# A change to a kernel

A Trainium2 kernel in Tile. Each change is traced through the code before it is run; then its result is given, and at the end why.

## The inputs

From the reference program:

~~~python
D_MODEL = 1024
BATCH = 1
SEQ = 1024
DEPTH = 1
CHUNK = 64
PLE_DIM = 256
N_MIXERS = 3
LN_EPS = 1e-5
DEEPNORM_ALPHA = (2 * DEPTH) ** 0.25
DEEPNORM_BETA = (8 * DEPTH) ** -0.25
A_HEADS = 4
A_DK = D_MODEL // 8
A_DV = D_MODEL // 4
A_CONV = 4
B_HEADS = 4
B_DK = D_MODEL // 8
B_DV = D_MODEL // 4
B_RANK = 16
B_TAU = 16.0
C_EXPAND = 128
C_HEADS = D_MODEL // C_EXPAND
C_DV = D_MODEL // C_HEADS
N_EXPERTS = 16
N_GROUPS = 4
EXPERTS_PER_GROUP = N_EXPERTS // N_GROUPS
TOP_K = 2
D_EXPERT = D_MODEL // 2
N_A = (DEPTH + N_MIXERS - 1) // N_MIXERS
N_B = (DEPTH + N_MIXERS - 2) // N_MIXERS
N_C = DEPTH // N_MIXERS
A_PROJ = 2 * A_HEADS * A_DK + 2 * A_HEADS * A_DV + 2 * A_HEADS
B_PROJ = 2 * B_HEADS * B_DK + 2 * B_HEADS * B_DV + B_RANK
C_PROJ = 2 * C_HEADS * C_EXPAND + 2 * C_HEADS * C_DV
kernel_name = 'hybrid_mlstm_gla_hgrn2_moe_trunk'
~~~

The reference program's inputs, by name, type and shape:

~~~text
x: float32 [1, 1024, 1024]
p: float32 [1, 1, 1024, 256]
ln1_g: float32 [1, 1024]
ln1_b: float32 [1, 1024]
ln2_g: float32 [1, 1024]
ln2_b: float32 [1, 1024]
mlstm_w_in: float32 [1, 1024, 3080]
mlstm_conv: float32 [1, 4, 1024]
mlstm_gate_b: float32 [1, 8]
mlstm_norm_g: float32 [1, 1024]
mlstm_w_out: float32 [1, 1024, 1024]
gla_w_in: float32 [0, 1024, 3088]
gla_w_a2: float32 [0, 16, 512]
gla_b_a: float32 [0, 512]
gla_norm_g: float32 [0, 1024]
gla_w_out: float32 [0, 1024, 1024]
hgrn_w_in: float32 [0, 1024, 4096]
hgrn_lb: float32 [1, 1024]
hgrn_norm_g: float32 [0, 1024]
hgrn_w_out: float32 [0, 1024, 1024]
router_w: float32 [1024, 16]
router_b: float32 [16]
exp_w_gate: float32 [1, 16, 1024, 512]
exp_w_up: float32 [1, 16, 1024, 512]
exp_w_down: float32 [1, 16, 512, 1024]
ple_w_proj: float32 [1, 256, 1024]
ple_w_gate: float32 [1, 1024, 1024]
~~~

## The kernel

This version passes the check below. Parts that the changes do not touch are left out, as marked.

~~~python
import math
from contextlib import ExitStack
from functools import partial
from itertools import islice
import numpy as np
import concourse.bacc as bacc
import concourse.bass as bass
import concourse.tile as tile
from concourse import mybir
from concourse.bass_utils import run_bass_kernel_spmd
F32 = mybir.dt.float32
F32R = mybir.dt.float32r
BF = mybir.dt.bfloat16
I32 = mybir.dt.int32
AF = mybir.ActivationFunctionType
ALU = mybir.AluOpType
AX = mybir.AxisListType
PSUM = bass.MemoryType.PSUM
DRAM = bass.MemoryType.DRAM
T = 1024
D = 1024
NT = T // 128
ND = D // 128
H = 4
DK = 128
DV = 256
NE = 16
DE = 512
NF = DE // 128
PLE = 256
EPS = 1e-5
ALPHA = 2.0 ** 0.25
KSCALE = DK ** -0.5
BIG = 1.0e38
NMINI = 8
OVER = 128 * NE + 64 * NMINI
NOVER = 16
ORDER = [r for p in zip(range(NMINI), range(NMINI, NE)) for r in p] + list(range(NE - NMINI, NMINI))
EARLY = 6
def trunk(ctx, tc, io, out):
    nc = tc.nc
    V, S, G, PE, SP = nc.vector, nc.scalar, nc.gpsimd, nc.tensor, nc.sync
    def pool(name, bufs=1, **kw):
        return tc.tile_pool(name=name, bufs=bufs, **kw)
    def f32(ap):
        return ap.bitcast(F32)
    def split(hi, lo, src, eng=None):
        S.activation(hi, src, AF.Copy)
        (eng or V).tensor_tensor(lo, src, f32(hi), op=ALU.subtract)
    def product(ps, terms, start=True, stop=True):
        n = len(terms)
        for i, (a, b) in enumerate(terms):
            PE.matmul(ps, a, b, start=start and i == 0, stop=stop and i == n - 1)
    const = ctx.enter_context(pool("const"))
    dram = ctx.enter_context(tc.tile_pool(name="dram", bufs=1, space=DRAM))
    num_d = dram.tile([NT, 128, H, DV], F32, name="num_d")
    sig_d = dram.tile([NT, 128, H, DV], F32, name="sig_d")
    row_d = dram.tile([2, H, T], F32, name="row_d")
    x1_d = dram.tile([T, D], F32, name="x1_d")
    y_d = dram.tile([OVER + 128 * NOVER, D], F32, name="y_d")
    cm = const.tile([128, 3, 128], F32, name="cm")
    ident, tri, mpos = cm[:, 0], cm[:, 1], cm[:, 2]
    identr = const.tile([128, 128], F32R, name="identr")
    onec = const.tile([128, 4], F32, name="onec")
    epsc = const.tile([128, 1], F32, name="epsc")
    epsa = const.tile([128, 1], F32, name="epsa")
    SPC = const.tile([128, H, NT, 4], F32, name="spc")
    den, ssq, hs, flo = (SPC[:, :, :, i] for i in range(4))
    rt = const
    slot = rt.tile([128, 2, NT], I32, name="slot")
    wtk = rt.tile([128, 2, NT], F32, name="wtk")
    tab = rt.tile([128, 2, NE], I32, name="tab")
    slf = rt.tile([128, 2, NT], F32, name="slf")
    rid = rt.tile([128, NE], I32, name="rid")
    trips = rt.tile([128, 1], I32, name="trips")
    obase = rt.tile([128, NE], F32, name="obase")
    oend = rt.tile([128, NE], F32, name="oend")
    c16 = rt.tile([128, 3, NE], F32, name="c16")
    io16, io16r, keyb = c16[:, 0], c16[:, 1], c16[:, 2]
    val0 = rt.tile([128, NT], F32, name="val0")
    slots1 = rt.tile([128, 192], BF, name="slots1")
    tokid = rt.tile([128, NT, 2], BF, name="tokid")
    pcol = rt.tile([128, 1], F32, name="pcol")
    trb = rt.tile([128, 2, 128], BF, name="trb")
    rb = rt.tile([128, NE], F32, name="rb")
    LG = rt.tile([128, NT, NE], F32, name="LG")
    cur = rt.tile([128, 2], F32, name="cur")
    skip = rt.tile([128, 1], F32, name="skip")
    SC = rt.tile([128, NT, NE], F32, name="SC")
    OH = rt.tile([128, 2, NT, NE], F32, name="OH")
    AB = rt.tile([128, NE, NT], BF, name="AB")
    RS = rt.tile([128, NE, NT], BF, name="RS")
    def routing_constants(p):
        s192 = p.tile([128, 1056], F32, name="s192", tag="wr", bufs=3)[:, :192]
        tk0 = p.tile([128, 1056], F32, name="tk0", tag="wr", bufs=3)[:, :2 * NT].rearrange("p (c i) -> p c i", c=NT)
# ... lines 96 to 108 left out
    with ExitStack() as pa:
# ... lines 110 to 117 left out
        sel = rp.tile([128, NT, 128], F32, name="sel", tag="wb", bufs=2)[:H, :H]
        taps = rp.tile([128, 2 * H, 4], F32, name="taps", bufs=1)
        gbias = rp.tile([128, 2 * H], F32, name="gbias", bufs=1)
        XH = [xpool.tile([128, ND, 512], F32R, name=f"xh{i}") for i in range(2)]
        XL = [xpool.tile([128, ND, 512], F32R, name=f"xl{i}") for i in range(2)]
        def load_x(half, k2):
            raw = rp.tile([128, T], F32, name="xr", tag="qk", bufs=4)
            halves = [raw[:, :512], raw[:, 512:]] if half == k2 == 0 else [raw]
            n = T // len(halves)
            for i, r in enumerate(halves):
                SP.dma_start(r, io["xt"][half, k2][:, n * i:n * i + n])
            for k in (2 * k2, 2 * k2 + 1):
                split(XH[half][:, k], XL[half][:, k], raw[:, 512 * (k % 2):512 * (k % 2) + 512])
        def load_w(src, n):
            raw, hi, lo = w_tiles(n)
            SP.dma_start(raw, src)
            split(hi, lo, raw)
            return hi, lo
        def w_tiles(n):
            return [wpool.tile([128, 1056], dt, name=f"w{i}", tag=f"w{i}", bufs=b)[:, :n]
                    for i, dt, b in (("r", F32, 3), ("h", F32R, 4), ("l", F32R, 4))]
# ... lines 139 to 154 left out
        QK = {}
        def qk_units(*us, first=False, between=lambda: None):
            w, z = {}, {}
            both = first_load() if first else [load_w(io["wqk"][u], ND * 128) for u in us]
            for u, hl in zip(us, both):
                w[u] = [p.rearrange("p (k c) -> p k c", k=ND) for p in hl]
                z[u] = rp.tile([128, T + 3], F32, name="z")
                G.memset(z[u][:, 0:3], 0.0)
            for half in range(2):
                if half:
                    between()
                ps = {u: pmm.tile([128, 512], F32, name="mm") for u in us}
# ... lines 167 to 175 left out
            for u in us:
                a = rp.tile([128, T], F32, name="qk", tag="qk", bufs=4)
# ... lines 178 to 183 left out
        def vo_weights(src, n):
            w = [load_w(src[:, 4 * i:4 * i + 4], 4 * n) for i in range(2)]
            return [[t.rearrange("p (k c) -> p k c", k=4) for t in p] for p in w]
        def vo_product(ps, w, t):
            half, o = divmod(t, 4)
            for k in range(ND):
                wh, wl = w[k // 4]
                xh = XH[half][:, k, 128 * o:128 * o + 128]
                xl = XL[half][:, k, 128 * o:128 * o + 128]
                product(ps, [(xh, wh[:, k % 4]), (xh, wl[:, k % 4]), (xl, wh[:, k % 4])],
                        k == 0, k == ND - 1)
        VH, VL = {}, {}
        zg = rp.tile([128, NT, 2 * H], F32, name="zg", bufs=1)
        def v_unit(h):
            n = 264 if h == 0 else 256
            w = vo_weights(io["wv0"] if h == 0 else io["wv"][h - 1], n)
            for t in range(NT):
                ps = pmm.tile([128, 512], F32, name="mm")
                vo_product(ps[:, :n], w, t)
                vh = rp.tile([128, 258], F32R, name="vh", bufs=9)
                vl = rp.tile([128, 258], F32R, name="vl", bufs=9)
# ... lines 205 to 210 left out
        def o_weights(h):
            return vo_weights(io["wo"][h], 256)
        def o_unit(h, w):
            for t in range(NT):
                ps = pmm.tile([128, 512], F32, name="mm")
                vo_product(ps[:, :256], w, t)
                sg = wpool.tile([128, 256], F32, name="sg", bufs=2)
                S.activation(sg, ps[:, :256], AF.Sigmoid)
                SP.dma_start(sig_d[t, :, h], sg)
        g4 = lambda name: rp.tile([128, NT, H], F32, name=name, bufs=1)
        li, lf, nlf, acol, bcol, wks = (g4(n) for n in ("li", "lf", "nlf", "acol", "bcol", "wks"))
        bc = rp.tile([128, H, 3, NT], F32, name="bc", bufs=1)
        decay = rp.tile([128, H, NT], F32, name="decay", bufs=1)
        def gates():
# ... lines 225 to 235 left out
            M = rp.tile([128, NT, 128], F32, name="M", tag="wt", bufs=2)[:H]
            mm = rp.tile([H, 3, NT], F32, name="mrow", bufs=1)
            mx = rp.tile([H, NT + 1], F32, name="mst", bufs=1)
            V.memset(mx[:, 0:1], 0.0)
            pt = psm.tile([128, 128], F32, name="sm")
# ... lines 241 to 243 left out
            br = [pmm.tile([128, 512], F32, name="mm") for _ in range(2)]
# ... lines 245 to 248 left out
            for c in range(NT):
                brow = rp.tile([H, 128], F32, name="brow")
# ... lines 251 to 256 left out
            wi = rp.tile([128, NT, 128], F32, name="wi", tag="wt", bufs=2)[:H]
# ... lines 258 to 260 left out
            pb = psm.tile([128, 128], F32, name="sm")
# ... lines 262 to 265 left out
            pa_ = psm.tile([128, 128], F32, name="sm")
# ... lines 267 to 269 left out
            pm = psm.tile([128, 128], F32, name="sm")
# ... lines 271 to 280 left out
        def rec(h):
            mb = rp.tile([128, NT, 128], F32, name="mb", bufs=1)
            SP.dma_start(mb.rearrange("p c j -> p (c j)"), row_d[0, h][None, :].to_broadcast([128, T]))
            wb = rp.tile([128, NT, 128], F32, name="wb", tag="wb", bufs=2)
            SP.dma_start(wb.rearrange("p c j -> p (c j)"), row_d[1, h][None, :].to_broadcast([128, T]))
            wt = rp.tile([128, NT, 128], F32, name="wt", tag="wt", bufs=2)
# ... lines 287 to 291 left out
            C = CH = CL = None
            small = lambda name: rp.tile([128, 128], F32R, name=name)
            for c in range(NT):
                cs = slice(128 * c, 128 * c + 128)
                st = psm.tile([128, 128], F32, name="sm")
                PE.matmul(st, kk[:, cs], q[:, cs], start=True, stop=True)
                P = rp.tile([128, 128], F32, name="P")
# ... lines 299 to 302 left out
                nu = pnu.tile([128, 258], F32, name="nu")
                if c:
                    qs = rp.tile([128, 128], F32, name="qs")
# ... lines 306 to 310 left out
                nb = rp.tile([128, 256], F32, name="nb", bufs=3)
                S.activation(nb, nu[:, :256], AF.Copy)
                SP.dma_start(num_d[c, :, h], nb)
                sq = rp.tile([128, 256], F32, name="sq", bufs=1)
# ... lines 315 to 318 left out
                kn = psm.tile([128, 128], F32, name="sm")
# ... lines 320 to 324 left out
                U = puu.tile([128, 258], F32, name="U")
                product(U, [(uh, vh), (uh, vl), (ul, vh)])
                Cn = rp.tile([128, 258], F32, name="C")
# ... lines 328 to 331 left out
                C = Cn
                CH = rp.tile([128, 258], F32R, name="CH")
                CL = rp.tile([128, 258], F32R, name="CL")
# ... lines 335 to 338 left out
        S.activation(epsa, epsc, AF.Copy, scale=ALPHA ** -2)
# ... lines 340 to 346 left out
        for h in range(H):
            rec(h)
            if h == 1:
                zt = rp.tile([128, T], F32, name="zt", tag="mb", bufs=1)
# ... lines 351 to 367 left out
        ng = wo.tile([128, ND], F32, name="ng")
        S.dma_start(ng, io["ng"])
        rr = wo.tile([128, ND, NE], F32, name="rr")
        lncol = wo.tile([128, 2, ND], F32, name="lncol")
        S.dma_start(rr, io["rw"])
        S.dma_start(lncol, io["lncol"])
        tmp = wo.tile([128, H, NT], F32, name="tmp")
        rd = wo.tile([128, H, NT], F32, name="rd")
        V.scalar_tensor_tensor(rd, den, -1.0, den, op0=ALU.mult, op1=ALU.max)
        V.tensor_tensor(rd, rd, flo, op=ALU.max)
        V.reciprocal(rd, rd)
        V.tensor_tensor(tmp, rd, rd, op=ALU.mult)
        V.tensor_tensor(tmp, tmp, ssq, op=ALU.mult)
        S.activation(tmp, tmp, AF.Sqrt, bias=epsc, scale=1.0 / DV)
        V.reciprocal(tmp, tmp)
        V.tensor_tensor(hs, rd, tmp, op=ALU.mult)
        WH, WL = [], []
        def load_wout(k):
            raw = wpool.tile([128, 1056], F32, name="wr", tag="wr", bufs=3)[:, :D]
            SP.dma_start(raw, io["wout"][:, k])
            wh = wo.tile([128, D], F32R, name=f"woh{k}")
            wl = wo.tile([128, D], F32R, name=f"wol{k}")
            S.activation(wh, raw, AF.Copy, scale=ng[:, k:k + 1])
            V.scalar_tensor_tensor(wl, raw, ng[:, k:k + 1], f32(wh), op0=ALU.mult, op1=ALU.subtract)
            WH.append(wh)
            WL.append(wl)
# ... lines 394 to 398 left out
        def turned(src, q, hi, lo, n=128):
            pt = ptr.tile([128, 4, 128], F32, name="tr")
            for k in range(4):
                PE.transpose(pt[:, k, :n], src[:n, 128 * (q + k):128 * (q + k) + 128], ident[:n, :n])
            split(hi, lo, pt[:, :, :n])
        def transposed(p, src, tagbase):
            res = [p.tile([128, ND, 128], F32R, name=f"{tagbase}{i}") for i in range(2)]
            def steps():
                for q in range(0, ND, 4):
                    turned(src, q, *[a[:, q:q + 4] for a in res])
                    yield
            return res, steps()
        def mixed(t, p):
            nm = yp.tile([128, H, DV], F32, name="nm")
            sg = yp.tile([128, H, DV], F32, name="sgm")
            SP.dma_start(nm, num_d[t])
            SP.dma_start(sg, sig_d[t])
            for h in range(H):
                S.activation(nm[:, h], nm[:, h], AF.Copy, scale=hs[:, h, t:t + 1])
            G.tensor_tensor(nm, nm, sg, op=ALU.mult)
            yield
            yield transposed(p, nm.rearrange("p h e -> p (h e)"), "yt")
        o_unit(3, w3)
        yt, chain = list(mixed(0, yp))[1]
# ... lines 423 to 425 left out
    rawp = ctx.enter_context(pool("wraw", bufs=4, reuse_waits="tile"))
    def new_raw():
        return rawp.tile([128, 2048], F32, name="wraw")
    pmm = ctx.enter_context(pool("pmm2", bufs=4, space=PSUM, reuse_waits="tile"))
    HOME = {}
    def mt(shape, dt, name, tag=None, **kw):
        return HOME[tag or name].tile(shape, dt, name=name, tag=tag or name, **{"bufs": 2, **kw})
    def home(p, names):
        HOME.update({n: p for n in names.split()})
    PIECES = {}
    def new_piece(kind):
        p = PIECES[kind]
        p.append(p.pop(0))
        lo = p[-1].tile([128, 2048], F32R, name="wlo")
        return p[-1].tile([128, 2048], F32R, name="whi"), lo
    QUEUE, LATER, clock, pieces = [], [], [0, 0], [0]
    def queue_piece(raw, shape, kind, eng=None):
        hi, lo = new_piece(kind)
        pieces[0] += 1
        eng = eng or (G if pieces[0] % 4 == 0 else V)
        left = [2]
        engs = eng if isinstance(eng, tuple) else (eng, eng)
        def chunk(c, e):
            S.activation(hi[:, c], raw[:, c], AF.Copy)
            e.tensor_tensor(lo[:, c], raw[:, c], f32(hi)[:, c], op=ALU.subtract)
            left[0] -= 1
        for i in range(2):
            QUEUE.append(partial(chunk, slice(1024 * i, 1024 * i + 1024), engs[i]))
        a, b = shape
        return (hi.rearrange("p (a b) -> p a b", a=a), lo.rearrange("p (a b) -> p a b", a=a), left)
    def use(piece):
        while len(piece) > 2 and piece[2][0]:
            QUEUE.pop(0)()
        return piece[:2]
    def splits(n):
        for _ in range(n):
            QUEUE.pop(0)()
    def tick():
        clock[0] += clock[1]
        if clock[1] and QUEUE and clock[0] % 2 == 0:
            QUEUE.pop(0)()
        if LATER and clock[0] % 4 == 1:
            next(LATER[0], None)
    def load_part(fetch, m, eng=None, kind=None):
        res = []
        for half in range(2):
            raw = new_raw() if fetch else RAW[m, half]
            if fetch:
                fetch(raw, m, half)
            res.append(queue_piece(raw, (4, 512) if m < 2 else (2, D), m if kind is None else kind,
                                   eng and eng[half]))
        return res
    def find_tokens(e, parts, nt=NT, p=None, pi=None):
        pi = pi or pix.tile([128, 512], F32, name="pi")
        new = p.tile if p else mt
        idx = [new([128, 1], I32, name="idx", bufs=3) for _ in parts]
        idf = new([128, 2, 2], F32, name="idf", bufs=1)
        for j, (a, b) in enumerate(parts):
            for c in range(nt):
                PE.matmul(pi[:b - a, 2 * j:2 * j + 2], e[:, c, a:b], tokid[:, c], start=c == 0, stop=c == nt - 1)
        for j, (a, b) in enumerate(parts):
            V.tensor_copy(idf[:b - a, j], pi[:b - a, 2 * j:2 * j + 2])
            V.tensor_tensor(idx[j][:b - a], idf[:b - a, j, 0:1], idf[:b - a, j, 1:2], op=ALU.add)
        return idx
    def gather_x(idx, n):
        xg = mt([128, D], F32, name="xg" if n == 128 else "xgm")
        G.indirect_dma_start(out=xg[:n], out_offset=None, in_=x1_d,
                             in_offset=bass.IndirectOffsetOnAxis(ap=idx[:n, :1], axis=0))
        return xg
    def tr_full(res, src, nk, name):
        if nk == NF:
            both = mt([128, 2, nk, 128], F32R, name=name)
            res += [both[:, i] for i in range(2)]
        else:
            res += [mt([128, nk, 128], F32R, name=f"{name}{i}") for i in range(2)]
        for q in range(0, nk, 4):
            turned(src, q, *[a[:, q:q + 4] for a in res])
            yield
    def tr_mini(res, src, nk, name):
        dst = mt([128, nk, 128], F32R, name=name, bufs=1)
        res.append(dst)
        for q in range(0, nk, 4):
            turned(src, q, dst[:, q:q + 4, :64], dst[:, q:q + 4, 64:], 64)
            yield
    def first_full(res, x, w, ps=None):
        ps = ps or pmm.tile([128, 512], F32, name="mm")
        res.append(ps)
        xh, xl = x
        for k in range(ND):
            wh, wl = use(w[k // 4])
            product(ps, [(xh[:, k], wh[:, k % 4]), (xh[:, k], wl[:, k % 4]),
                         (xl[:, k], wh[:, k % 4])], k == 0, k == ND - 1)
            yield
    def first_halves(res, x, w):
        res += [pmm.tile([128, 512], F32, name="mm") for _ in range(2)]
        xh, xl = x
        halves = [(ps[:, :256], slice(256 * i, 256 * i + 256)) for i, ps in enumerate(res)]
        for ps, c in halves:
            for k in range(ND):
                wh, wl = use(w[k // 4])
                product(ps, [(xh[:, k], wh[:, k % 4, c]), (xl[:, k], wh[:, k % 4, c])], k == 0, False)
                yield
        for ps, c in halves:
            for k in range(ND):
# ... lines 530 to 532 left out
    def first_mini(res, x, w, name, late=False):
        ps = pmm.tile([128, 512], F32, name="mm")
        for k in range(ND):
            wh, wl = use(w[k // 4])
            product(ps, [(x[0][:, k], wh[:, k % 4]), (x[0][:, k], wl[:, k % 4])], k == 0, k == ND - 1)
            if k == ND - 1:
                if late:
                    yield
                dst = mt([64, DE], F32, name=name, bufs=1)
                fold(ps, dst)
                res.append(dst)
            yield
    def part(f, *a):
        res = []
        return res, f(res, *a)
    def run(chain, n=NT * NE, also=None, first=0, every=1):
        for i, _ in zip(range(n), chain):
            tick()
            if also and i >= first and (i - first) % every == 0:
                next(also, None)
        if also:
            for _ in also:
                pass
    def now(chain):
        for _ in chain:
            pass
    def fold(ps, dst):
        t = mt([64, 512], F32, name="fold", bufs=1)
        S.activation(t, ps[64:], AF.Copy)
        V.tensor_tensor(dst, ps[:64], t, op=ALU.add)
    def silu(g, n):
        sg = mt([128, DE], F32, name="sg")
        S.activation(sg[:n], g[:n], AF.Silu)
        return sg
    def gated(sg, u, n):
        V.tensor_tensor(sg[:n], sg[:n], u[:n], op=ALU.mult)
        return sg
    def full_out(h, w, dst):
        hh, hl = h
        yo = mt([128, D], F32, name="yo")
        for n in range(2):
            ps = pmm.tile([128, 512], F32, name="mm")
# ... lines 575 to 583 left out
    def mini_out(h, w, dst):
        yo = mt([128, D], F32, name="yo")
        for n in range(2):
            ps = pmm.tile([128, 512], F32, name="mm")
# ... lines 588 to 597 left out
    used = [0, 0]
    def carve(*shape):
        n = math.prod(shape)
        j = 0 if used[0] + n <= D else 1
        v = space[j][:, used[j]:used[j] + n]
        used[j] += n
        assert used[j] <= D
        if len(shape) > 1:
            names = "abc"[:len(shape)]
            v = v.rearrange(f"p ({' '.join(names)}) -> p {' '.join(names)}", **dict(zip(names, shape)))
        return v
    FETCH, IDX, X, XM, WG, WU, WD = ({} for _ in range(7))
    mini = lambda i: ORDER[i] < NMINI
    def fetcher(r):
        if r == 0:
            FETCH[0] = lambda raw, m, half: SP.dma_start(raw, W3[m][0, half])
            return
        ev = SP.value_load(rid[0:1, ORDER[r]:ORDER[r] + 1], min_val=0, max_val=NE - 1)
        def fetch(raw, m, half):
            SP.dma_start(raw, W3[m][bass.ds(ev, 1), half].rearrange("o p f -> (o p) f"))
        FETCH[r] = fetch
    def late_fetch(raw, m, half):
        ev = S.value_load(rid[0:1, ORDER[1]:ORDER[1] + 1], min_val=0, max_val=NE - 1)
        S.dma_start(raw, W3[m][bass.ds(ev, 1), half].rearrange("o p f -> (o p) f"))
    def mark(e, v, width):
        for c in range(NT):
            V.tensor_scalar(e[:, c, :width], slots1[:, :width], v[:, c:c + 1], None, op0=ALU.is_equal)
    def locate(r):
        e = ORDER[r]
        X[r] = gather_x(tab[:, 0, e:e + 1], 128)
        if mini(r):
            XM[r] = gather_x(tab[:, 1, e:e + 1], 64)
    def turn(r):
        rows, X[r] = X[r], []
        return tr_full(X[r], rows, ND, "xt")
    def turn_mini(r):
        rows, XM[r] = XM[r], []
        return tr_mini(XM[r], rows, ND, "xm")
    def raw_of(src):
        raw = new_raw()
        SP.dma_start(raw, src)
        return raw
    def embed():
        for t in range(NT):
# ... lines 642 to 644 left out
            for n in range(2):
                ns = slice(512 * n, 512 * n + 512)
                ps = pmm.tile([128, 512], F32, name="mm")
# ... lines 648 to 656 left out
    PP = []
    pm_, pe_ = ExitStack(), ExitStack()
    with ExitStack() as pb_:
# ... lines 660 to 665 left out
        RW = sp.tile([128, ND, 2, NE], F32R, name="RW", bufs=1)
        RZ = sp.tile([128, ND, 2, NE], F32R, name="RZ", bufs=1)
        st2 = sp.tile([32, NE], F32, name="st2", bufs=1)
        S.dma_start(st2, io["st2"])
        gr = sp.tile([128, 2, ND, NE], F32, name="gr", bufs=1)
        ones = sp.tile([128, 128], F32, name="ones", bufs=1)
        cs = sp.tile([128, 2, NE], F32, name="cs", bufs=1)
# ... lines 673 to 679 left out
        pc = pix.tile([128, 512], F32, name="pi")
        PE.matmul(pc[:, :2 * NE], ones, cs.rearrange("p a e -> p (a e)"), start=True, stop=True)
        V.tensor_copy(cs.rearrange("p a e -> p (a e)"), pc[:, :2 * NE])
        MV = {}
        g1 = op.tile([128, D], F32, name="g1", bufs=1)
        b1 = op.tile([128, D], F32, name="b1", bufs=1)
        XR = {}
        def residual(t):
            XR[t] = oq.tile([128, D], F32, name="xres")
            SP.dma_start(XR[t], io["x"][128 * t:128 * t + 128])
        def project(t, yt):
            yth, ytl = yt
            last = t == NT - 1
            z = op.tile([128, D], F32, name="zres")
            xr = XR[t]
            bs = sp.tile([128, 2, 6], F32, name="bs", bufs=2)
            ZX[t] = z
            ps = [pmm.tile([128, 512], F32, name="mm") for _ in range(2)]
# ... lines 698 to 704 left out
        def normed(t, n):
            ns = slice(512 * n, 512 * n + 512)
            z = ZX[t]
            ps, xr, bs = PZ[t]
            V.scalar_tensor_tensor(z[:, ns], xr[:, ns], ALPHA, ps[n], op0=ALU.mult, op1=ALU.add)
            yield
            V.bn_stats(bs[:, n], z[:, ns])
            yield
        def stats(t):
            mv = sp.tile([128, 4], F32, name="mv", bufs=3)
            V.bn_aggr(mv[:, 0:2], PZ[t][2])
            S.activation(mv[:, 2:3], mv[:, 1:2], AF.Sqrt, bias=epsc)
            yield
            V.reciprocal(mv[:, 2:3], mv[:, 2:3])
            V.scalar_tensor_tensor(mv[:, 3:4], mv[:, 0:1], -1.0, mv[:, 2:3], op0=ALU.mult, op1=ALU.mult)
            shift = sp.tile([128, NE], F32, name="shift", bufs=3)
            V.scalar_tensor_tensor(shift, cs[:, 0], mv[:, 3:4], cs[:, 1], op0=ALU.mult, op1=ALU.add)
            MV[t] = mv, shift
            yield
        def store1(t, z):
            mv = MV[t][0]
            V.scalar_tensor_tensor(z, z, mv[:, 0:1], g1, op0=ALU.subtract, op1=ALU.mult)
            yield
            V.scalar_tensor_tensor(z, z, mv[:, 2:3], b1, op0=ALU.mult, op1=ALU.add)
            SP.dma_start(x1_d[128 * t:128 * t + 128], z)
            yield
        def logits(t, bank=None):
            xt, turn = transposed(op, ZX[t], "xt")
            yield from turn
            pl = (bank or pix).tile([128, 512], F32, name="mm" if bank else "pi")
            for k in range(ND):
                product(pl[:32, :128], [(RW[:, k].rearrange("p a e -> p (a e)"), xt[0][:, k]),
                                        (RZ[:, k].rearrange("p a e -> p (a e)"), xt[1][:, k])],
                        k == 0, k == ND - 1)
            with tc.high_priority(offset=200):
                lt = sp.tile([32, 128], F32, name="lt", bufs=2)
                V.tensor_copy(lt, pl[:32, :128])
            yield
            PE.matmul(pl[:, 256:256 + NE], lt, st2, start=True, stop=True)
            mv, shift = MV[t]
            with tc.high_priority(offset=200):
                V.scalar_tensor_tensor(LG[:, t], pl[:, 256:256 + NE], mv[:, 2:3], shift, op0=ALU.mult, op1=ALU.add)
            yield
        def select(c0, c1, new=None):
# ... lines 749 to 751 left out
            def fresh(*sh):
                made.append(sp.tile([128, *sh], F32, name=f"sel{len(made)}_{n}", bufs=1 if n > 1 else 2))
                return made[-1]
# ... lines 755 to 757 left out
            def places(res, a, m):
                w = new(m, 16).rearrange("p m (j i) -> p m j i", j=4)
                V.memset(w.rearrange("p m j i -> p m (j i)")[:, :, 0:16:5], 0.0)
                for j in range(4):
                    for op, i in (ALU.is_ge, slice(0, j)), (ALU.is_gt, slice(j + 1, 4)):
                        if i.stop > i.start:
                            tt(w[:, :, j, i], a[:, :, i], a[:, :, j:j + 1].to_broadcast([128, m, i.stop - i.start]), op=op)
                V.tensor_reduce(res, w.rearrange("p m j i -> p (m j) i"), axis=AX.X, op=ALU.add)
# ... lines 766 to 793 left out
        def first_tokens():
            ab = AB[:, 0, :EARLY]
            inc = sp.tile([128, EARLY], BF, name="inc")
            e = yp.tile([128, EARLY, 128], BF, name="e0", tag="sgm")
            p = pmm.tile([128, 512], F32, name="mm")
# ... lines 799 to 811 left out
            xg = op.tile([128, D], F32, name="xg0", tag="xt0")
# ... lines 813 to 816 left out
        ZX, PZ, RAW = {}, {}, {}
        E = mybir.EngineType
# ... lines 819 to 863 left out
        chain = project(t, yt)
# ... lines 865 to 878 left out
        schain = store1(t - 1, ZX[t - 1])
# ... lines 880 to 883 left out
        home(pe_.enter_context(pool("moe", side="right", reuse_waits="tile")),
             "xgm xt0 xt1 ht sg yo idx idf ohb ef wi svb bs mv")
        space = [mt([128, D], F32, name="space", tag=f"xt{i}") for i in range(2)]
        for k in range(2):
            PIECES[k] = [pe_.enter_context(pool(f"moew{2 * k + i}", side="right", reuse_waits="tile"))
                         for i in range(2)]
        fetcher(0)
        WG[0] = load_part(None, 0, [V, G])
        splits(3)
        nchain = [normed(t, n) for n in range(2)]
        next(nchain[0])
        next(nchain[1])
        splits(1)
        xchain = turn(0)
        run(xchain, 1)
# ... lines 899 to 901 left out
        run(l7, 1)
        now(xchain)
        WU[0] = load_part(None, 1, [G, G])
        splits(1)
        run(l7, 1)
        g, gchain = part(first_full, X[0], WG[0])
        run(gchain, 1)
        now(nchain[0])
        now(nchain[1])
        st = stats(t)
        next(st)
        next(schain)
        run(gchain, 1)
        run(l7, 1)
        splits(2)
        wd0 = [new_raw() for _ in range(2)]
        for i in range(2):
            FETCH[0](wd0[i], 2, i)
        next(st)
        run(lchain, 1)
        run(gchain, 1)
        run(l7, 1)
        run(gchain, 1)
        incl = op.tile([128, 2 * D], BF, name="incl", tag="xt0")[:, :NE * NT].rearrange("p (e c) -> p e c", e=NE)
        select(NT - 2, NT, carve)
        splits(1)
        V.tensor_tensor_scan(incl.rearrange("p e c -> p (e c)"), RS.rearrange("p e c -> p (e c)"),
                             AB.rearrange("p e c -> p (e c)"), 0.0, op0=ALU.mult, op1=ALU.add)
        now(store1(t, ZX[t]))
        now(gchain)
        sg = silu(g[0], 128)
        u, chain = part(first_halves, X[0], WU[0])
        run(chain, 16)
        flat = lambda a: a.rearrange("p a b -> p (a b)")
        pp = pmm.tile([128, 512], F32, name="mm")
# ... lines 937 to 940 left out
    with pe_:
        PIECES[2] = [pe_.enter_context(pool(f"moew{i}", reuse_waits="tile")) for i in range(4, 6)]
        home(pe_.enter_context(pool("moex", reuse_waits="tile")), "xg")
        home(pm_.enter_context(pool("moem", reuse_waits="tile")), "xm hm gs us fold e")
        last = NE - 1
        first_slot = lambda i: 128 * ORDER[i] + 64 * min(ORDER[i], NMINI)
# ... lines 947 to 952 left out
        def fetch(r, m):
            return load_part(FETCH[r], m)
        def out_full(r, h):
            b0 = first_slot(r)
            def store(yo, n):
                if r == last:
                    ns = slice(512 * n, 512 * n + 512)
                    SP.dma_start(y_d[b0:b0 + 128, ns], yo[:, ns])
                elif n:
                    SP.dma_start(y_d[b0:b0 + 128], yo)
            return full_out(h, WD[r], store)
        def out_mini(r, h):
            b0 = first_slot(r) + 128
            return mini_out(h, WD[r], lambda yo: SP.dma_start(y_d[b0:b0 + 64], yo[:64]))
        prefs = tri.rearrange("p (e c) -> p e c", e=NE)
# ... lines 968 to 974 left out
        big2 = carve(NE, NE)
        def gate(i):
            c = slice(256 * i, 256 * i + 256)
            tt(sg[:, c], sg[:, c], u[i][:, :256], op=ALU.mult)
        h32 = mt([128, NF, 128], F32, name="h32", tag="ht")
        def turn32(i):
            p = ptr.tile([128, 4, 128], F32R, name="tr")
            for k in (2 * i, 2 * i + 1):
                PE.transpose(f32(p)[:, k], sg[:, 128 * k:128 * k + 128], ident)
            S.activation(h32[:, 2 * i:2 * i + 2], f32(p)[:, 2 * i:2 * i + 2], AF.Copy)
        yo0 = []
        def down32():
            yo = mt([128, D], F32, name="yo")
            ps = [pmm.tile([128, 512], F32, name="mm") for _ in range(2)]
            for k in (0, 2):
                for n in range(2):
                    ns = slice(512 * n, 512 * n + 512)
                    for j in range(2):
                        PE.matmul(ps[n], h32[:, k + j], wd0[k // 2].rearrange("p (a b) -> p a b", a=2)[:, j, ns],
                                  start=k + j == 0, stop=k + j == NF - 1)
                        if k + j == NF - 1:
                            S.activation(yo[:, ns], ps[n], AF.Copy)
                        yield
            yo0.append(yo)
        def fill_table():
            pi = pix.tile([128, 512], F32, name="pi")
            for j, (a, b) in enumerate(((0, 128), (128, 192))):
                for k in range(2):
                    for c in range(NT):
                        PE.matmul(pi[:b - a, 32 * j:32 * j + 32], em[:, k, c, a:b], ids[:, k, c],
                                  start=k + c == 0, stop=k + c == NT)
            idf = mt([128, 2, 2, NE], F32, name="idf", bufs=1)
            for j, n in enumerate((128, 64)):
                V.tensor_copy(idf[:n, j], pi[:n, 32 * j:32 * j + 32])
                tt(tab[:n, j], idf[:n, j, 0], idf[:n, j, 1], op=ALU.add)
        run(chain, 8)
        gate(0)
        V.tensor_copy(flat(prefs), prefp)
        V.tensor_scalar(prefs[:, 0, EARLY:], prefs[:, 0, EARLY:], skip, None, op0=ALU.subtract)
        V.scalar_tensor_tensor(val0, prefs[:, 0], 192.0, AB[:, 0], op0=ALU.is_lt, op1=ALU.mult)
        run(chain)
        turn32(0)
        gate(1)
        V.scalar_tensor_tensor(val0, prefs[:, 0], 1.0, val0, op0=ALU.add, op1=ALU.mult)
        eb = mt([128, NT, 64], BF, name="eb", tag="ht")
        tt(eb, slots1[:, None, 128:192].to_broadcast([128, NT, 64]),
           val0[:, :, None].to_broadcast([128, NT, 64]), op=ALU.is_equal)
        V.scalar_tensor_tensor(key, cntp, 16.0, keyb, op0=ALU.mult, op1=ALU.add)
        V.tensor_copy(cnt, cntp)
        chain = down32()
        run(chain, 1)
        XM[0] = gather_x(find_tokens(eb, [(0, 64)])[0], 64)
        WD[0] = [queue_piece(r, (2, D), 2, G) for r in wd0]
        tt(cnt[:, 0:1], cnt[:, 0:1], skip, op=ALU.subtract)
        tt(big, cols(key), rows(key), op=ALU.is_gt)
        V.tensor_reduce(rank, big, axis=AX.X, op=ALU.add)
        run(chain, 1)
        turn32(1)
        splits(1)
        V.tensor_scalar(cap, rank, float(NMINI), 64.0, op0=ALU.is_lt, op1=ALU.mult)
        tt(big2, cols(rank), rows(io16), op=ALU.is_equal)
        V.tensor_scalar(cap, cap, 128.0, None, op0=ALU.add)
        tt(big2, big2, cols(io16), op=ALU.mult)
        tt(fit, pref, over_e(cap), op=ALU.is_lt)
        V.tensor_reduce(idr, big2, axis=AX.X, op=ALU.add)
        V.scalar_tensor_tensor(v1, pref, 1.0, fit, op0=ALU.add, op1=ALU.mult)
        V.tensor_copy(rid, idr)
        fetcher(1)
        for half in range(2):
            RAW[0, half] = new_raw()
            FETCH[1](RAW[0, half], 0, half)
        pk, qk = carve(2, NT, NE), carve(2, NT, NE)
        va, rk = carve(2, NT), carve(2, NT)
        one = r1()
        V.tensor_scalar(one, rank, float(ORDER[1]), None, op0=ALU.is_equal)
        tt(qk[:, 0], v1, AB.rearrange("p e c -> p c e"), op=ALU.mult)
        tt(qk[:, 0], qk[:, 0], over_e(one), op=ALU.mult)
        V.tensor_reduce(va[:, 0], qk[:, 0], axis=AX.X, op=ALU.add)
        em = mt([128, 2, NT, 192], BF, name="e", bufs=1)
        mark(em[:, 0], va[:, 0], 128)
        run(chain, 2)
        splits(1)
        run(chain, 3)
        X[1] = gather_x(find_tokens(em[:, 0], [(0, 128)])[0], 128)
        splits(1)
        now(turn_mini(0))
        run(chain)
        splits(1)
# ... lines 1063 to 1065 left out
        V.tensor_reduce(rk, qk, axis=AX.X, op=ALU.add)
        V.tensor_reduce(va, pk, axis=AX.X, op=ALU.add)
        oh = qk
        ids = mt([128, 2, NT, 2, NE], BF, name="ids", tag="ht")
        for k in range(2):
# ... lines 1071 to 1074 left out
        mark(em[:, 0], va[:, 0], 192)
        RAW[1, 0] = new_raw()
        late_fetch(RAW[1, 0], 1, 0)
        gm, chain = part(first_mini, XM[0], WG[0], "gs")
        run(chain, 5)
        WG[1] = [queue_piece(RAW[0, 0], (4, 512), 0, V)]
        splits(1)
        run(chain)
        splits(1)
        S.dma_start(y_d[:128], yo0[0])
        WG[1].append(queue_piece(RAW[0, 1], (4, 512), 0, G))
        splits(1)
        um, chain = part(first_mini, XM[0], WU[0], "us", True)
        run(chain, 6)
        now(turn(1))
        mark(em[:, 1], va[:, 1], 192)
        run(chain, 2)
        splits(1)
        sg = silu(gm[0], 64)
        run(chain)
        sg = gated(sg, um[0], 64)
        hm = sg
        fetcher(2)
        RAW[1, 1] = new_raw()
        FETCH[1](RAW[1, 1], 1, 1)
        WU[1] = load_part(None, 1, [V, G])
        g, chain = part(first_full, X[1], WG[1])
        run(chain, 3)
        fill_table()
        locate(2)
        run(chain, 1)
        splits(1)
        run(chain, 2)
        hmt, c2 = part(tr_mini, hm, NF, "hm")
        now(c2)
        splits(3)
        run(chain)
        sg = silu(g[0], 128)
        clock[1] = 1
        WG[2] = fetch(2, 0)
        def slots():
            V.tensor_scalar(base, rank, float(NMINI), 64.0, op0=ALU.min, op1=ALU.mult)
            yield
            V.scalar_tensor_tensor(base, rank, 128.0, base, op0=ALU.mult, op1=ALU.add)
            yield
            tt(cnt, cnt, cap, op=ALU.subtract)
            yield
            room = SPC.rearrange("p h t i -> p (h t i)")
# ... lines 1123 to 1173 left out
        chain = out_mini(0, hmt)
        run(chain)
        WD[1] = load_part(FETCH[1], 2, [G, V])
# ... lines 1177 to 1282 left out
        with tc.If(n_over > 0), tc.For_i(0, n_over):
# ... lines 1284 to 1295 left out
            own = [(new_piece(0), op.tile([128, 2048], F32, name="y")) for _ in range(2)]
            W = {}
            def fetch(m):
                for half in range(2):
                    G.indirect_dma_start(out=own[half][1], out_offset=None,
                                         in_=W3[m].rearrange("e i p f -> (e i p) f"),
                                         in_offset=bass.IndirectOffsetOnAxis(ap=wi[:, half:half + 1], axis=0))
            def parts(m):
                for half, ((hi, lo), raw) in enumerate(own):
                    for c in (slice(0, 1024), slice(1024, 2048)):
                        split(hi[:, c], lo[:, c], raw[:, c])
                    W[half] = [a.rearrange("p (a b) -> p a b", a=4 if m < 2 else 2) for a in (hi, lo)]
# ... lines 1308 to 1322 left out
            for m in range(2):
                parts(m)
                fetch(m + 1)
                now(first_full(gu, x, W, ptr.tile([128, 512], F32, name="tr")))
# ... lines 1327 to 1331 left out
            pd = [ptr.tile([128, 512], F32, name="tr") for _ in range(2)]
# ... lines 1333 to 1345 left out
        def rows2(t):
            y = op.tile([128, 2, D], F32, name="y")
            for k in range(2):
                G.indirect_dma_start(out=y[:, k], out_offset=None, in_=y_d,
                                     in_offset=bass.IndirectOffsetOnAxis(ap=slot[:, k, t:t + 1], axis=0))
            YR[t] = y
        def own2(t, eng=SP):
            z = mt([128, D], F32, name="z", tag=("xg", "yo")[t % 2])
            eng.dma_start(z, x1_d[128 * t:128 * t + 128])
            ZR[t] = z
# ... lines 1356 to 1368 left out
        def norm2(t):
            z, mv = Z[t]
            V.scalar_tensor_tensor(z, z, mv[:, 0:1], g2, op0=ALU.subtract, op1=ALU.mult)
            V.reciprocal(mv[:, 2:3], mv[:, 2:3])
            V.scalar_tensor_tensor(z, z, mv[:, 2:3], b2, op0=ALU.mult, op1=ALU.add)
        def turn2(t, i):
            if i == 0:
                XT[t] = [mt([128, ND, 128], F32R, name=f"x2t{j}", tag=f"xt{j}") for j in range(2)]
            turned(Z[t][0], 4 * i, *[a[:, 4 * i:4 * i + 4] for a in XT[t]])
        def gate2(t, c, ps):
            n = c.stop - c.start
            s = so[:, (c.start // 512) % 2, c.start % 512:c.start % 512 + n]
            S.activation(s, ps, AF.Sigmoid)
            def finish():
                V.tensor_tensor(PP[t][:, c], PP[t][:, c], s, op=ALU.mult)
                (V if t == NT - 1 else G).tensor_tensor(PP[t][:, c], PP[t][:, c], Z[t][0][:, c], op=ALU.add)
                if t == NT - 1:
                    SP.dma_start(out[128 * t:128 * t + 128, c], PP[t][:, c])
                elif c.stop == D:
                    SP.dma_start(out[128 * t:128 * t + 128], PP[t])
            return finish
        def product2(ps, t, c, ks):
            for k in ks:
                wh, wl = WE[k // 2][:2]
                product(ps, [(XT[t][0][:, k], wh[:, k % 2, c]), (XT[t][0][:, k], wl[:, k % 2, c]),
                             (XT[t][1][:, k], wh[:, k % 2, c])], k == 0, k == ND - 1)
        ZR, YR, Z, XT = {0: z0}, {}, {}, {}
# ... lines 1396 to 1401 left out
        WE = WU[NE] + [queue_piece(raws[i], (2, D), 0, (V, G)[i]) for i in range(2)]
        chain = embed()
# ... lines 1404 to 1423 left out
        for t in range(NT):
            ps = [pmm.tile([128, 512], F32, name="mm") for _ in range(2)]
# ... lines 1426 to 1447 left out
            else:
                ends = ps[1], pmm.tile([128, 512], F32, name="mm")
# ... lines 1450 to 1481 left out
    low = (i[:, None] <= i[None, :])
# ... lines 1483 to 1499 left out
def _build(nc, shapes):
    io = {n: nc.dram_tensor(n, s, F32, kind="ExternalInput").ap() for n, s in shapes.items()}
    out = nc.dram_tensor("out", (T, D), F32, kind="ExternalOutput").ap()
    with tile.TileContext(nc, schedule_with_timeline_sim=True) as tc, ExitStack() as ctx:
        trunk(ctx, tc, io, out)
def kernel(**inputs):
    arrays = _layout(**inputs)
    nc = bacc.Bacc("TRN2", target_bir_lowering=False, num_devices=1)
    _build(nc, {n: a.shape for n, a in arrays.items()})
    r = run_bass_kernel_spmd(nc, [arrays], core_ids=[0])
    return r.results[0]["out"].reshape(1, T, D)
~~~

## The check

Each version is built for the chip and then run in the instruction-level simulator with its race detector on. The run must end, and the outputs must be finite and agree with the reference within bounds. A version can fail by a data race, a semaphore race, a deadlock, NaN or inf, wrong values, a read of memory that it has not written, or a refusal by the build. The simulator fills memory that was never written with NaN and refuses most reads of bytes that still belong to an earlier tile. Tile gives a tile its slot at its first write; tiles of one tag take their slots in the order in which the code first writes them, while other ready work may be reordered; a deadlock over slots is found when the kernel is built.

## Change 1, to the kernel above

~~~diff
--- before.py
+++ after.py
@@ -453,6 +453,19 @@
             QUEUE.append(partial(chunk, slice(1024 * i, 1024 * i + 1024), engs[i]))
         a, b = shape
         return (hi.rearrange("p (a b) -> p a b", a=a), lo.rearrange("p (a b) -> p a b", a=a), left)
+    def queue_apart(raw, shape, kind):
+        hi, lo = new_piece(kind)
+        left = [2]
+        cs = [slice(1024 * i, 1024 * i + 1024) for i in range(2)]
+        def high(c):
+            S.activation(hi[:, c], raw[:, c], AF.Copy)
+            left[0] -= 1
+        def low(c, eng):
+            eng.tensor_tensor(lo[:, c], raw[:, c], f32(hi)[:, c], op=ALU.subtract)
+        QUEUE.extend(partial(high, c) for c in cs)
+        a, b = shape
+        return ((hi.rearrange("p (a b) -> p a b", a=a), lo.rearrange("p (a b) -> p a b", a=a), left),
+                [partial(low, c) for c in cs])
     def use(piece):
         while len(piece) > 2 and piece[2][0]:
             QUEUE.pop(0)()
@@ -475,7 +488,7 @@
             res.append(queue_piece(raw, (4, 512) if m < 2 else (2, D), m if kind is None else kind,
                                    eng and eng[half]))
         return res
-    def find_tokens(e, parts, nt=NT, p=None, pi=None):
+    def find_tokens(e, parts, nt=NT, p=None, pi=None, before=()):
         pi = pi or pix.tile([128, 512], F32, name="pi")
         new = p.tile if p else mt
         idx = [new([128, 1], I32, name="idx", bufs=3) for _ in parts]
@@ -483,6 +496,7 @@
         for j, (a, b) in enumerate(parts):
             for c in range(nt):
                 PE.matmul(pi[:b - a, 2 * j:2 * j + 2], e[:, c, a:b], tokid[:, c], start=c == 0, stop=c == nt - 1)
+        now(before)
         for j, (a, b) in enumerate(parts):
             V.tensor_copy(idf[:b - a, j], pi[:b - a, 2 * j:2 * j + 2])
             V.tensor_tensor(idx[j][:b - a], idf[:b - a, j, 0:1], idf[:b - a, j, 1:2], op=ALU.add)
@@ -525,8 +539,8 @@
                 wh, wl = use(w[k // 4])
                 product(ps, [(xh[:, k], wh[:, k % 4, c]), (xl[:, k], wh[:, k % 4, c])], k == 0, False)
                 yield
-        for ps, c in halves:
-            for k in range(ND):
+        for k in range(ND):
+            for ps, c in halves:
                 wh, wl = w[k // 4][:2]
                 product(ps, [(xh[:, k], wl[:, k % 4, c])], False, k == ND - 1)
                 yield
@@ -901,9 +915,15 @@
         l7 = logits(t, pmm)
         run(l7, 1)
         now(xchain)
-        WU[0] = load_part(None, 1, [G, G])
+        WU[0], lows = [], []
+        for half in range(2):
+            piece, low = queue_apart(RAW[1, half], (4, 512), 1)
+            WU[0].append(piece)
+            lows += low
         splits(1)
+        lows[0](G)
         run(l7, 1)
+        splits(1)
         g, gchain = part(first_full, X[0], WG[0])
         run(gchain, 1)
         now(nchain[0])
@@ -913,7 +933,7 @@
         next(schain)
         run(gchain, 1)
         run(l7, 1)
-        splits(2)
+        splits(1)
         wd0 = [new_raw() for _ in range(2)]
         for i in range(2):
             FETCH[0](wd0[i], 2, i)
@@ -927,7 +947,8 @@
         splits(1)
         V.tensor_tensor_scan(incl.rearrange("p e c -> p (e c)"), RS.rearrange("p e c -> p (e c)"),
                              AB.rearrange("p e c -> p (e c)"), 0.0, op0=ALU.mult, op1=ALU.add)
-        now(store1(t, ZX[t]))
+        for low in lows[1:]:
+            low(V)
         now(gchain)
         sg = silu(g[0], 128)
         u, chain = part(first_halves, X[0], WU[0])
@@ -1007,15 +1028,14 @@
             for j, n in enumerate((128, 64)):
                 V.tensor_copy(idf[:n, j], pi[:n, 32 * j:32 * j + 32])
                 tt(tab[:n, j], idf[:n, j, 0], idf[:n, j, 1], op=ALU.add)
-        run(chain, 8)
-        gate(0)
         V.tensor_copy(flat(prefs), prefp)
         V.tensor_scalar(prefs[:, 0, EARLY:], prefs[:, 0, EARLY:], skip, None, op0=ALU.subtract)
         V.scalar_tensor_tensor(val0, prefs[:, 0], 192.0, AB[:, 0], op0=ALU.is_lt, op1=ALU.mult)
         run(chain)
+        gate(0)
         turn32(0)
+        V.scalar_tensor_tensor(val0, prefs[:, 0], 1.0, val0, op0=ALU.add, op1=ALU.mult)
         gate(1)
-        V.scalar_tensor_tensor(val0, prefs[:, 0], 1.0, val0, op0=ALU.add, op1=ALU.mult)
         eb = mt([128, NT, 64], BF, name="eb", tag="ht")
         tt(eb, slots1[:, None, 128:192].to_broadcast([128, NT, 64]),
            val0[:, :, None].to_broadcast([128, NT, 64]), op=ALU.is_equal)
@@ -1023,14 +1043,20 @@
         V.tensor_copy(cnt, cntp)
         chain = down32()
         run(chain, 1)
-        XM[0] = gather_x(find_tokens(eb, [(0, 64)])[0], 64)
-        WD[0] = [queue_piece(r, (2, D), 2, G) for r in wd0]
+        schain = store1(NT - 1, ZX[NT - 1])
+        next(schain)
+        XM[0] = gather_x(find_tokens(eb, [(0, 64)], before=schain)[0], 64)
         tt(cnt[:, 0:1], cnt[:, 0:1], skip, op=ALU.subtract)
         tt(big, cols(key), rows(key), op=ALU.is_gt)
         V.tensor_reduce(rank, big, axis=AX.X, op=ALU.add)
         run(chain, 1)
         turn32(1)
-        splits(1)
+        WD[0], lows = [], []
+        for raw in wd0:
+            piece, low = queue_apart(raw, (2, D), 2)
+            WD[0].append(piece)
+            lows += low
+        splits(4)
         V.tensor_scalar(cap, rank, float(NMINI), 64.0, op0=ALU.is_lt, op1=ALU.mult)
         tt(big2, cols(rank), rows(io16), op=ALU.is_equal)
         V.tensor_scalar(cap, cap, 128.0, None, op0=ALU.add)
@@ -1052,14 +1078,14 @@
         V.tensor_reduce(va[:, 0], qk[:, 0], axis=AX.X, op=ALU.add)
         em = mt([128, 2, NT, 192], BF, name="e", bufs=1)
         mark(em[:, 0], va[:, 0], 128)
-        run(chain, 2)
-        splits(1)
-        run(chain, 3)
+        run(chain)
+        now(turn_mini(0))
         X[1] = gather_x(find_tokens(em[:, 0], [(0, 128)])[0], 128)
-        splits(1)
-        now(turn_mini(0))
-        run(chain)
-        splits(1)
+        for low in lows[:2]:
+            low(V)
+        RAW[1, 0] = new_raw()
+        late_fetch(RAW[1, 0], 1, 0)
+        WG[1] = [queue_piece(RAW[0, half], (4, 512), 0, V) for half in range(2)]
         for k in range(2):
             tt(qk[:, k], OH[:, k], over_e(rank), op=ALU.mult)
             tt(pk[:, k], OH[:, k], v1, op=ALU.mult)
@@ -1067,47 +1093,44 @@
         V.tensor_reduce(va, pk, axis=AX.X, op=ALU.add)
         oh = qk
         ids = mt([128, 2, NT, 2, NE], BF, name="ids", tag="ht")
+        gm, chain = part(first_mini, XM[0], WG[0], "gs")
+        run(chain, 5)
+        splits(1)
         for k in range(2):
             tt(oh[:, k], rk[:, k, :, None].to_broadcast([128, NT, NE]), over_e(io16), op=ALU.is_equal)
         for k in range(2):
             V.tensor_scalar(ids[:, k, :, 0], oh[:, k], pcol, None, op0=ALU.mult)
             tt(ids[:, k, :, 1], oh[:, k], tokid[:, :, 0:1].to_broadcast([128, NT, NE]), op=ALU.mult)
-        mark(em[:, 0], va[:, 0], 192)
-        RAW[1, 0] = new_raw()
-        late_fetch(RAW[1, 0], 1, 0)
-        gm, chain = part(first_mini, XM[0], WG[0], "gs")
-        run(chain, 5)
-        WG[1] = [queue_piece(RAW[0, 0], (4, 512), 0, V)]
-        splits(1)
         run(chain)
         splits(1)
         S.dma_start(y_d[:128], yo0[0])
-        WG[1].append(queue_piece(RAW[0, 1], (4, 512), 0, G))
-        splits(1)
         um, chain = part(first_mini, XM[0], WU[0], "us", True)
         run(chain, 6)
         now(turn(1))
-        mark(em[:, 1], va[:, 1], 192)
+        splits(1)
+        mark(em[:, 0], va[:, 0], 192)
         run(chain, 2)
+        sg = silu(gm[0], 64)
         splits(1)
-        sg = silu(gm[0], 64)
         run(chain)
         sg = gated(sg, um[0], 64)
         hm = sg
+        mark(em[:, 1], va[:, 1], 192)
+        for low in lows[2:]:
+            low(V)
         fetcher(2)
         RAW[1, 1] = new_raw()
         FETCH[1](RAW[1, 1], 1, 1)
-        WU[1] = load_part(None, 1, [V, G])
+        WU[1] = load_part(None, 1, [V, V])
         g, chain = part(first_full, X[1], WG[1])
-        run(chain, 3)
+        run(chain, 4)
         fill_table()
+        splits(2)
         locate(2)
-        run(chain, 1)
-        splits(1)
-        run(chain, 2)
         hmt, c2 = part(tr_mini, hm, NF, "hm")
         now(c2)
-        splits(3)
+        run(chain, 2)
+        splits(2)
         run(chain)
         sg = silu(g[0], 128)
         clock[1] = 1
~~~

### Trace

1. Hunks, in order.
 - `queue_apart`: takes a piece pair, queues two ACT high copies, returns two low subtractions. It touches `whi`/`wlo`.
 - `find_tokens` gains `before`, drained between the matmuls and the V copies.
 - `first_halves`: second phase has k outside and bank inside.
 - `WU[0]` uses `queue_apart`; one low on G, three on V after the scan. Split counts change.
 - `now(store1(t, ZX[t]))` leaves the `pb_` block. It returns in the `pe_` block as `schain`.
 - `run(chain, 8); gate(0)` becomes `run(chain)`, `gate(0)`; the second `val0` line precedes `gate(1)`.
 - `WD[0]` uses `queue_apart` after `turn32(1)`, with `splits(4)`; lows come in two pairs.
 - `turn_mini(0)`, `late_fetch`, `WG[1]`, both `mark`s and `silu` move. `WU[1]` lows both go to V. Split counts change around `fill_table`.

2. Is each `WU[0]` high written before its low? `WG[0]` queues 4 chunks, and `splits(3)` and `splits(1)` drain them. `queue_apart` then queues 4: half 0 chunks 0 and 1, half 1 chunks 0 and 1. `splits(1)` emits high 0, and `lows[0](G)` reads chunk 0. The second `splits(1)` emits high 1, the reduced `splits(1)` emits high 2, and the one after `select` emits high 3. `for low in lows[1:]` follows. All four pairs are in order, and QUEUE is empty.

3. Does `left` let a consumer run ahead of the lows? It counts only highs, so `use` would return a piece whose low part is missing. The first reader of `WU[0]` is `first_halves`, called after `lows[1:]`. `WD[0]`'s printed reader is `out_mini(0, hmt)`, after `lows[2:]`. `down32` reads the raw `wd0`, not the pieces. No reader precedes a low.

4. Operands of the lows: `tensor_tensor` on SBUF tiles, on G or V, is legal; no PSUM operand is involved. Lambdas bind the slice through `partial`, so no late-binding fault exists.

5. `first_halves` second phase: 8 k × 2 halves = 16 yields, as before. The first trip is k=0 half 0 with start False; the middle is k=3 half 1; the last is k=7 half 1 with stop True. The two accumulators are separate `pmm` tiles, hence separate banks. The start flag is used only at k=0 of phase one, once per bank. Interleaving therefore clears no other group's bits, which the Trainium skill's PSUM page limits to the bank and quadrants written.

6. Are the gates complete? With the new order half 0 would be finished only at step 31 of 32. `gate(0)` now follows the full `run(chain)`, so it reads a closed sum. `turn32(0)` reads columns 0–255 after `gate(0)`; `turn32(1)` reads 256–511 after `gate(1)`.

7. PSUM slots, `pmm` bufs=4: `u` holds two and `pp` one, so `down32` first takes the fourth. Its second bank needs one release. Both gates and the reads of `prefp` and `cntp` are traced before `down32` starts. None waits on `down32`, so there is no cycle.

8. `store1` generator: `next(schain)` emits the first V op. The matmuls come next, then `now(before)` emits the second V op and `SP.dma_start(x1_d...)`. Is the gather after it? `gather_x` is called with the returned index, so the store to `x1_d` is traced before the indirect read. Tile orders the two through the DRAM tile. The gather of `X[1]` is later still.

9. Are `z`, `g1`, `b1` and `mv` still alive? They come from `op` and `sp`. The original call sat inside `with ExitStack() as pb_`; the new one sits after it. The lines that enter `op` and `sp` (660–665) are left out, so their stack is not visible. If they close with `pb_`, then `moew4`, `moew5`, `moex` and `moem` may take their bytes. What is written there before the store? `h32` and `eb` have tag `ht` in the right-side `moe` pool, and `yo` and `idx` likewise. The first writes to `moew4/5` are in `splits(4)`, after the store. `xg` (`moex`) and `e` (`moem`) come later still. `XM[0]`'s rows use `xgm` in `moe`. So no printed write precedes the last read of `z` in the trace. Tile's release of a tile depends on all its accessors. What remains open is whether the builder refuses a use after the pool closes; the Trainium skill does not say. This stays a real risk.

10. `WD[0]`: QUEUE is empty beforehand, so `splits(4)` emits exactly its four highs. Kind 2 has two fresh pools, one per half. `lows[:2]` covers `wd0[0]`, `lows[2:]` covers `wd0[1]`.

11. Raw slots, bufs=4. Expert 1's two `RAW[0, half]` reuse the slots of `RAW[1, *]`, whose last readers are `lows[1:]`, already traced. `RAW[1, 0]` needs `wd0[0]` free: `down32` finished, highs done, `lows[:2]` just before. `RAW[1, 1]` needs `wd0[1]`: `lows[2:]` comes just before it. No fetch waits on a later reader.

12. `WG[1]` is now created before `first_mini(XM[0], WG[0])` reads the same pools. Does it overwrite `WG[0]`? The slot is taken at the first write. `run(chain, 5)` covers k=0..4, so half 0's readers k=0..3 are traced before the first split. Chunk 1 of half 0 follows `run(chain)`. Half 1's first write comes after `now(turn(1))`, past k=7. `clock[1]` is 0, so `tick` pops nothing early. Four pops: half 0, half 0, half 1, half 1, all before `first_full(X[1], WG[1])`.

13. `late_fetch` now sits earlier: `rid` is written by `V.tensor_copy(rid, idr)` before it. `fetcher(1)` also reads `rid` earlier, so the value exists.

14. `em`: `mark(..., 128)` feeds `find_tokens`. `mark(em[:, 0], ..., 192)` follows with `va` already reduced over both k. `em[:, 1]` is marked before `fill_table`. `ids` (tag `ht`, third tile) is first written after `down32` finished with `h32` and after `eb`'s matmuls.

15. `um` with late=True: 6 steps, then 2 (k=6, k=7 with the late yield), then `run(chain)` folds. `silu(gm[0])` follows the completed gm chain. `gated` follows `um[0]`.

16. `WU[1]`: 4 chunks queued. `run(chain, 4)` covers k=0..3, `splits(2)` does half 0 and the later `splits(2)` half 1. QUEUE is empty at `clock[1] = 1`, as before. The old `WU[0]` readers are all traced.

17. Weighing: order, counts, slots and accumulation flags close. The riskiest new access is `schain`'s read of `z`, `g1`, `b1` and `mv` after `pb_`. It closes as far as no new-pool tile is written before `find_tokens(eb, ..., before=schain)` drains it. If it fails, it would fail at the build. No printed line shows a certain fault, so the forecast is that it passes, with that reservation.

Verdict before the run: it passes the check (chance of passing: 62 in 100).

### Result

The version passed the check.

## Why change 1 passed

A near version deadlocked:

~~~text
DeadlockException: Deadlock detected!
Tile wraw_5924 (needed by I-5934, InstDMACopy from kernel.py::635) is waiting for a slot of tag 'wraw' (without tag= or offset=, a tile's tag is its name) of pool 'wraw' (bufs=4); all of that tag's slots are held by wraw_5667, wraw_5668, wraw_5867, wraw_5869.
If the tiles on a line above must be live at the same time, raise bufs= for their tag or give some of them another tag.
  line 1522, in kernel: _build(nc, {n: a.shape for n, a in arrays.items()})
  line 1517, in _build: with tile.TileContext(nc, schedule_with_timeline_sim=True) as tc, ExitStack() as ctx:
~~~

From that version to this one:

~~~diff
--- before.py
+++ after.py
@@ -1052,4 +1052,10 @@
         run(chain, 1)
         turn32(1)
+        WD[0], lows = [], []
+        for raw in wd0:
+            piece, low = queue_apart(raw, (2, D), 2)
+            WD[0].append(piece)
+            lows += low
+        splits(4)
         V.tensor_scalar(cap, rank, float(NMINI), 64.0, op0=ALU.is_lt, op1=ALU.mult)
         tt(big2, cols(rank), rows(io16), op=ALU.is_equal)
@@ -1076,4 +1082,6 @@
         now(turn_mini(0))
         X[1] = gather_x(find_tokens(em[:, 0], [(0, 128)])[0], 128)
+        for low in lows[:2]:
+            low(V)
         RAW[1, 0] = new_raw()
         late_fetch(RAW[1, 0], 1, 0)
@@ -1109,5 +1117,6 @@
         hm = sg
         mark(em[:, 1], va[:, 1], 192)
-        WD[0] = [queue_piece(r, (2, D), 2, V) for r in wd0]
+        for low in lows[2:]:
+            low(V)
         fetcher(2)
         RAW[1, 1] = new_raw()
~~~

The place most easily broken is the `wraw` tag, which has `bufs=4`. At `RAW[1, 0] = new_raw()` its slots belong to the two `wd0` tiles and expert 1's two `RAW[0, half]`. The `WG[1]` splits that read the latter come after `late_fetch`, so only `wd0[0]` can make room. Its readers are `down32`, two high copies and two low subtractions. The passing version puts `run(chain)`, `splits(4)` and `for low in lows[:2]` before `late_fetch`. `lows[2:]` also frees `wd0[1]` before `RAW[1, 1]`, but that fetch does not depend on it: the four `WG[1]` splits traced earlier already free both `RAW[0, half]` slots.

The near version queued both `WD[0]` pieces only after `mark(em[:, 1], va[:, 1], 192)`. At `late_fetch` all four holders therefore still had readers to come. The message shows this: `wraw_5924`, needed by DMA I-5934, waits while `wraw_5667`, `wraw_5668`, `wraw_5867` and `wraw_5869` hold the tag. Counting places its line 635 on the `S.dma_start` of `late_fetch`. The holders are likely the `wd0` pair and the `RAW[0, half]` pair.

The deciding rule, from the message and the code order, is that a slot must be released by readers traced before the tile that needs it, where the later reads cannot run first. Why the scheduler could not run the later reads first is not printed; the high copies share the ACT queue with this DMA, which is a likely reason. The near version gave no program.

The trace in hindsight. The forecast was right. Step 11 decided it: it names `wd0[0]` as the slot that `RAW[1, 0]` needs and `lows[:2]` as its last readers. Step 10 supports it with the four highs in `splits(4)`. One sentence of step 11 is false: `RAW[1, 1]` does not need `wd0[1]`. The four `WG[1]` pops that step 12 counts are all traced before it and free both `RAW[0, half]` slots, and the tag gives any free slot. The step's conclusion stands. Step 17 ranked the late `store1` as the riskiest access, while the near run broke at the slots of step 11. Step 9 rested on the left-out lines that enter `op` and `sp`; the pass settles that neither the build nor the simulator objects to `z`, `g1`, `b1` and `mv` being used there. It settles nothing about a chip.

To carry over. When splits or subtractions that read a staging tile are deferred, list the holders of its tag at each new fetch and check that every reader of one holder, low subtractions included, is traced before that fetch.
